# A change to a kernel

A Trainium2 kernel in raw Bass for eight cores. Each change is traced through the code before it is run; then its result is given, and at the end why.

## The inputs

From the reference program:

~~~python
D_MODEL = 1024
BATCH = 8
SEQ = 2048
DEPTH = 2
GRID_W = 64
CTX_LEN = 256
ROPE_THETA = 10000.0
EPS = 1e-6
Q_BLOCK = 128
MLA_HEADS = 8
MLA_Q_RANK = 256
MLA_KV_RANK = 128
MLA_NOPE = 64
MLA_ROPE = 32
MLA_V = 64
MLA_QK = MLA_NOPE + MLA_ROPE
NA_HEADS = 8
NA_HEAD_DIM = 64
NA_ROWS_MAX = 8
NA_COLS = 16
NA_DIM = NA_HEADS * NA_HEAD_DIM
GQA_HEADS = 8
GQA_KV_HEADS = 2
GQA_HEAD_DIM = 64
GQA_WINDOW = 128
DIFF_HEADS = 4
DIFF_HEAD_DIM = 64
FFN_HIDDEN = -(-8 * D_MODEL // (3 * 256)) * 256
EVEN_IN = [MLA_Q_RANK, MLA_KV_RANK, MLA_ROPE, NA_DIM, NA_DIM, NA_DIM]
EVEN_MIX = MLA_HEADS * MLA_V + NA_DIM
ODD_IN = [GQA_HEADS * GQA_HEAD_DIM, GQA_KV_HEADS * GQA_HEAD_DIM, GQA_KV_HEADS * GQA_HEAD_DIM,
          DIFF_HEADS * 2 * DIFF_HEAD_DIM, DIFF_HEADS * 2 * DIFF_HEAD_DIM, DIFF_HEADS * 2 * DIFF_HEAD_DIM]
ODD_MIX = GQA_HEADS * GQA_HEAD_DIM + DIFF_HEADS * 2 * DIFF_HEAD_DIM
def setup_inputs(seed: int = 0) -> dict:
    key = jax.random.key(seed)
    keys = list(jax.random.split(key, 48))
    def nrm(shape, s):
        return jax.random.normal(keys.pop(), shape, jnp.float32) * s
    def gain(n):
        return 1.0 + nrm((n,), 0.02)
    d = D_MODEL
    inp = {}
    inp['x'] = nrm((BATCH, SEQ, d), 1.0)
    inp['c'] = nrm((BATCH, d), 1.0)
    inp['ctx'] = nrm((BATCH, CTX_LEN, d), 1.0)
    inp['c_ctx'] = nrm((d,), 1.0)
    inp['l0_ada_w'] = nrm((d, 6 * d), 0.5 * d ** -0.5)
    inp['l0_ada_b'] = nrm((6 * d,), 0.02)
    inp['l0_norm1_g'] = gain(d)
    inp['l0_norm2_g'] = gain(d)
    inp['l0_w_in'] = nrm((d, sum(EVEN_IN)), d ** -0.5)
    inp['l0_mla_qa_g'] = gain(MLA_Q_RANK)
    inp['l0_mla_w_uq'] = nrm((MLA_Q_RANK, MLA_HEADS * MLA_QK), MLA_Q_RANK ** -0.5)
    inp['l0_mla_kva_g'] = gain(MLA_KV_RANK)
    inp['l0_mla_w_ukv'] = nrm((MLA_KV_RANK, MLA_HEADS * (MLA_NOPE + MLA_V)), MLA_KV_RANK ** -0.5)
    inp['l0_mla_qn_g'] = gain(MLA_QK)
    inp['l0_mla_kn_g'] = gain(MLA_QK)
    inp['l0_na_qn_g'] = gain(NA_HEAD_DIM)
    inp['l0_na_kn_g'] = gain(NA_HEAD_DIM)
    inp['l0_na_rpb'] = nrm((NA_HEADS, 2 * NA_ROWS_MAX - 1, 2 * NA_COLS - 1), 0.1)
    inp['l0_w_out'] = nrm((EVEN_MIX, d), EVEN_MIX ** -0.5)
    inp['l0_ffn_w_gate'] = nrm((d, FFN_HIDDEN), d ** -0.5)
    inp['l0_ffn_w_up'] = nrm((d, FFN_HIDDEN), d ** -0.5)
    inp['l0_ffn_w_down'] = nrm((FFN_HIDDEN, d), FFN_HIDDEN ** -0.5)
    inp['l1_ada_w'] = nrm((d, 6 * d), 0.5 * d ** -0.5)
    inp['l1_ada_b'] = nrm((6 * d,), 0.02)
    inp['l1_norm1_g'] = gain(d)
    inp['l1_norm2_g'] = gain(d)
    inp['l1_w_in'] = nrm((d, sum(ODD_IN)), d ** -0.5)
    inp['l1_gqa_qn_g'] = gain(GQA_HEAD_DIM)
    inp['l1_gqa_kn_g'] = gain(GQA_HEAD_DIM)
    inp['l1_gqa_sink'] = nrm((GQA_HEADS,), 0.5)
    inp['l1_diff_qn_g'] = gain(DIFF_HEAD_DIM)
    inp['l1_diff_kn_g'] = gain(DIFF_HEAD_DIM)
    inp['l1_diff_lq1'] = nrm((DIFF_HEAD_DIM,), 0.1)
    inp['l1_diff_lk1'] = nrm((DIFF_HEAD_DIM,), 0.1)
    inp['l1_diff_lq2'] = nrm((DIFF_HEAD_DIM,), 0.1)
    inp['l1_diff_lk2'] = nrm((DIFF_HEAD_DIM,), 0.1)
    inp['l1_diff_subln_g'] = gain(2 * DIFF_HEAD_DIM)
    inp['l1_w_out'] = nrm((ODD_MIX, d), ODD_MIX ** -0.5)
    inp['l1_ffn_w_gate'] = nrm((d, FFN_HIDDEN), d ** -0.5)
    inp['l1_ffn_w_up'] = nrm((d, FFN_HIDDEN), d ** -0.5)
    inp['l1_ffn_w_down'] = nrm((FFN_HIDDEN, d), FFN_HIDDEN ** -0.5)
    return inp
~~~

## The kernel

This version passes the check below. Parts that the changes do not touch are left out, as marked.

~~~python
import numpy as np
import concourse.bass as bass
import concourse.mybir as mybir
from concourse.bass_utils import run_bass_kernel_spmd
from concourse.alu_op_type import AluOpType as ALU
from contextlib import ExitStack
F32 = mybir.dt.float32
BF16 = mybir.dt.bfloat16
AF = mybir.ActivationFunctionType
AX = mybir.AxisListType
D = 1024
T = 2304
# ... lines 13 to 19 left out
CH = [(0, 512), (512, 512), (1024, 512), (1536, 512), (2048, 256)]
NOB = 18
PC, _n = {}, 0
for _k, _w in [('n10', 8), ('n20', 8), ('n11', 8), ('n21', 8), ('sub', 1), ('qa', 2), ('kva', 1), ('qnn', 1), ('qnr', 1), ('knn', 1), ('knr', 1),
               ('naq', 1), ('nak', 1), ('gq', 1), ('gk', 1), ('dq', 1), ('dk', 1), ('sink', 4), ('lam', 256), ('b0', 48), ('b1', 48), ('cv', 16)]:
# ... lines 25 to 32 stand in the diff
    def tab(h, rep):
        fr = (10000.0 ** (-np.arange(0, h, 2, dtype=np.float32) / np.float32(h))).astype(np.float32)
        ar = rows.astype(np.float32)[:, None] * fr[None, :]
# ... lines 36 to 39 left out
        return np.ascontiguousarray(np.stack([cos, sin], axis=1).astype(np.float32))
# ... lines 41 to 60 left out
def _view(a, off, dims):
    return bass.AP(a.tensor, a.offset + off, [list(a.ap[0])] + [list(x) for x in dims])
# ... lines 63 to 69 left out
    def up(self, key):
        assert key not in self.now, key
        self.n += self.step
        self.now[key] = self.n
        return self.step
    def __getitem__(self, key):
        return 1 if self.told is None else self.told[key]
def ring(items, n, base=0):
    return {it: (base + i % n, items[i - n] if i >= n else None) for i, it in enumerate(items)}
# ... lines 79 to 84 left out
def roped(st, it):
    return it[1] < 4 and (it[0] in ('kr', 'qr') or it[0] == 'hd' and st == 'P1')
def proj_items(st):
    o, out = ORD[st], []
# ... lines 89 to 103 stand in the diff
        if st == 'P0b':
            for j in range(4):
                out += [('hd', c, 'nq', j), ('hd', c, 'nk', j)] + v[j]
        else:
            w = [[('gv', c, t)] if t < ntile(c) else [] for t in range(4)]
            out += [('hd', c, 'gk', 0)]
# ... lines 110 to 135 stand in the diff
    out = [(m, 0, N, ()) for m in (16, 17)]
    if c == 4:
        return out
    if kind in ('mla', 'dif'):
# ... lines 140 to 167 left out
    for kind in kinds:
# ... lines 169 to 211 left out
def program(told):
    nc = bass.Bass("TRN2", target_bir_lowering=False)
    es = ExitStack()
    def din(name, shape):
        return nc.dram_tensor(name, list(shape), F32, kind="ExternalInput").ap()
    xin = din("xin", [8, 128, T])
    pcol_d = din("pcol", [128, NPC])
    mats_d = din("mats", [128, NMT])
# ... lines 220 to 225 left out
    ada_d = {l: din(f"ada{l}", [D, 6 * D]) for l in (0, 1)}
# ... lines 227 to 229 left out
    y_out = nc.dram_tensor("y", [8, 128, S], F32, kind="ExternalOutput").ap()
    X = {n: nc.dram_tensor(n, [8, 128, T], F32).ap() for n in ('x_mid0', 'x_l1', 'x_mid1')}
    X['xin'], X['y'] = xin, y_out
    HD = {n: nc.dram_tensor('h_' + n, [8, 128, T], BF16).ap() for n in ('n10', 'n20', 'n11', 'n21')}
# ... lines 234 to 240 stand in the diff
    lamt = sb("lamt", [128, 4])
    es_sink = sb("es_sink", [128, 4])
    subS = sb("subS", [128, 1])
# ... lines 244 to 246 left out
    pb = [ps[:, b * 512:(b + 1) * 512] for b in range(8)]
    pair = [ps[:, s * 1024:(s + 1) * 1024].rearrange("p (a n) -> p a n", a=2) for s in range(2)]
    def at(kb, free, dt=BF16):
        n = int(np.prod(free)) * (2 if dt == F32 else 1)
        o = int(kb * 512)
        assert o + n <= ARN, (kb, free)
        a = arena[:, o:o + n]
        if dt == F32:
            a = a.bitcast(F32)
        if len(free) == 2:
            a = a.rearrange("p (a b) -> p a b", a=free[0])
        elif len(free) == 3:
            a = a.rearrange("p (a b c) -> p a b c", a=free[0], b=free[1])
        return a
# ... lines 261 to 266 stand in the diff
    gq, gk, gv = at(13.5, (4, S)), at(45.5, (T,)), at(125, (18, 192))
    dq, dk, dv = at(29.5, (4, S)), at(99, (4, T)), at(171.5, (18, 512))
    mixA = at(99, (4, T))
    eb = at(125, (8 * 1472,))
# ... lines 271 to 277 stand in the diff
                    kro=[at(168 + 2 * i, (512,), F32) for i in range(2)], A=[at(172 + 2 * i, (512,), F32) for i in range(2)],
                    B=[at(176 + 2 * i, (512,), F32) for i in range(2)], R=[at(180 + 2 * i, (512,), F32) for i in range(4)],
                    cs=[at(188 + 4 * i, (2, 512), F32) for i in range(2)]),
        'P0b': dict(wi=at(153, (8, 1536)), h=[at(63 + 8 * i, (8, 512)) for i in range(2)], sq=[at(79 + i, (512,)) for i in range(6)],
                    R=[at(85 + 2 * i, (512,), F32) for i in range(4)], tab=[at(93, (1472,), F32), at(117, (1472,), F32)]),
        'P1': dict(wi=[at(149 + 4.5 * k, (2304,)) for k in range(5)] + [at(4.5 * k, (2304,)) for k in range(3)],
                   h=[at(56 + 8 * i, (8, 512)) for i in range(2)], sq=[at(50 + i, (512,)) for i in range(6)],
                   qb=[at(146 + i, (512,)) for i in range(2)], R=[at(72 + 2 * i, (512,), F32) for i in range(4)],
                   A=[at(132 + 2 * i, (512,), F32) for i in range(5)], B=[at(142 + 2 * i, (512,), F32) for i in range(2)],
                   cs=[(at(199, (512,), F32), at(201, (512,), F32)), (at(80, (512,), F32), at(190, (512,), F32))]),
# ... lines 288 to 294 stand in the diff
        'A0b': dict(PT=[at(a, (2, 512)) for a in (63, 65, 67, 69, 173, 175)], mixB=[at(71 + 4 * i, (4, 512)) for i in range(2)],
                    rc=[at(79 + 2 * i, (512,), F32) for i in range(2)], x=at(83, (8, 512), F32), h2=at(117, (8, 512)),
                    tmp=[at(193 + 2 * i, (512,), F32) for i in range(2)], R=at(197, (512,), F32), wo=at(177, (8, 1024))),
# ... lines 298 to 318 left out
    def sig(name, step=1):
        sigs[name] = Sig(nc, told, name, step)
        return sigs[name]
    CONST = sig('const', 16)
    MATS = sig('mats', 16)
# ... lines 324 to 330 stand in the diff
    FREE_D = [sig(f'free_d{b}') for b in range(8)]
    END = {n: sig('end_' + n) for n in ('pe', 'act', 'dve', 'pool', 'sp')}
    WGT = {n: sig('w_' + n, 16) for n in ('wi', 'wuq', 'wukv', 'wo', 'wg0', 'wg1', 'wg2', 'wg3', 'wu0', 'wu1', 'wu2', 'wu3', 'wd')}
    XT = sig('xt', 16)
    CS = [sig(f'cs{i}', 16) for i in range(2)]
    HL = [sig(f'hl{i}', 16) for i in range(2)]
    HST = [sig(f'hst{i}', 16) for i in range(2)]
# ... lines 338 to 340 left out
    VFILL = sig('vfill')
    XSQ = sig('xsq')
    SQ = sig('sq')
    QB = sig('qb')
    RS = sig('rs')
    NX = sig('nx')
# ... lines 347 to 352 stand in the diff
    RCD = sig('rcd')
    LND = sig('lnd')
    RCA = sig('rca')
# ... lines 356 to 371 left out
    def slot_of(st, c):
        return ORD[st].index(c) % 2
    def before(st, c, n=2):
        i = ORD[st].index(c)
        return ORD[st][i - n] if i >= n else None
# ... lines 377 to 384 stand in the diff
        return FREE_D[b].h, FREE_D[b][(st,) + it]
    def mix_of(st, g):
        if g[0] == 'dif':
            return MIX.h, MIX[(st,) + g]
        B = pv_bank(st, g)
# ... lines 390 to 400 left out
    def hd_out(it):
        t0, N = CH[it[1]]
# ... lines 403 to 405 left out
    def vout(st, it):
        m = CH[it[1]][0] // 128 + it[2]
        if it[0] == 'gv':
            return _view(gv, m * 192, [[128, 2], [1, 64]]), (2, 64)
        if st == 'P1':
            return dv[:, m, :], None
        v = vv if st == 'P0a' else nv
        return _view(v, m * 768, [[192, 4], [128, 2], [1, 64]]), (4, 2, 64)
    SLOT, PTS, PTP = {}, {}, {}
# ... lines 415 to 429 left out
    def prev_c(st, c, n=1):
# ... lines 431 to 435 left out
        if st in ('F0', 'F1'):
            return ('A0b', ORD['A0b'][-1]) if st == 'F0' else ('A1', ORD['A1'][-1])
        return None
    NX_OF = {'A0b': ('n20', 0, 2), 'A1': ('n21', 1, 2), 'F0': ('n11', 1, 1), 'P0a': ('n10', 0, 1)}
    def mods(st, c):
        _, l, n = NX_OF[st]
        s = 1 if c == 4 else 0
        o = 0 if n == 1 else 24
        return (lambda b: modA[l, n][:, b, s:s + 1]), (lambda b: mod[l][:, o + b, s:s + 1]), MODS[l, n]
    def pe(e):
        held = {}
        def fill(banks, key):
            seen = []
            for b in banks:
                if b in held and held[b] not in seen:
                    seen.append(held[b])
                    e.wait_ge(*freed(*held[b]))
# ... lines 453 to 459 stand in the diff
            q = (st,) + it
            b = PR[st]['q'][it][0]
            sl = slot_of(st, c)
            fill((b,), q)
            if kind in ('cq', 'ckv', 'kr'):
                col = {'cq': 128 * it[2], 'ckv': 256, 'kr': 384}[kind]
                e.wait_ge(WGT['wi'].h, WGT['wi'][st])
                e.wait_ge(H.h, H[st, c])
                for k in range(8):
                    ins = e.matmul(pb[b][:, 0:N], m['wi'][k][:, col:col + 128], m['h'][sl][:, k, 0:N], start=(k == 0), stop=(k == 7))
            elif kind in ('qr', 'qn'):
                col = 512 + it[2] * 128 if kind == 'qr' else it[2] * 128
                e.wait_ge(WGT['wuq'].h, WGT['wuq'][st])
                e.wait_ge(*fin_of(st, ('cq', c, 0)))
                e.wait_ge(*fin_of(st, ('cq', c, 1)))
# ... lines 475 to 496 left out
        def sums(st, it):
# ... lines 498 to 501 left out
            sl = slot_of(st, c)
            if it in PR[st]['ss']:
                b = PR[st]['ss'][it][0]
                sq = lambda i: m['sq'][PR[st]['sq'][i][0]][:, 0:N]
# ... lines 506 to 515 stand in the diff
                    ins = e.matmul(out, mt('one'), sq(it), start=False, stop=True)
                elif kind == 'ckv':
                    ins = e.matmul(out, mt('one'), sq(it), start=True, stop=True)
                elif kind == 'qn':
                    e.matmul(out, mt('blk'), sq(it), start=True, stop=False)
                    ins = e.matmul(out, mt('rs%d' % (it[2] % 2)), sq(('qr', c, it[2] // 2)), start=False, stop=True)
                elif kind == 'kn':
# ... lines 523 to 528 stand in the diff
            if roped(st, it):
                fill((7,), (q, 'rot'))
# ... lines 531 to 533 left out
        def ada(l, s, aw, b, key):
            fill((b,), key)
            e.wait_ge(CT.h, CT['c'])
            for j in range(4):
                for k in range(8):
                    ins = e.matmul(pb[b][:, 2 * j:2 * j + 2], aw[:, k, j * 128:(j + 1) * 128], cTb[:, 2 * k:2 * k + 2], start=(k == 0), stop=(k == 7))
            ins.then_inc(FULL[b].h, FULL[b].up(key))
        def scores(st, s):
# ... lines 542 to 545 left out
            sl = SLOT[key]
# ... lines 547 to 551 left out
            elif s[0] == 'op':
                c = s[1]
                t0, N = CH[c]
# ... lines 555 to 594 left out
        def values(st, s):
# ... lines 596 to 602 left out
            B = pv_bank(st, s[1:4])
# ... lines 604 to 624 left out
        def norm_sum(st, c, b, h):
            N = CH[c][1]
            fill((b,), (st, 'nss', c))
            e.wait_ge(XSQ.h, XSQ[st, c, 7 if st[0] == 'F' else 3])
# ... lines 629 to 631 left out
        for ph, st in enumerate(PHASES):
            begin(e, 'pe', ph)
# ... lines 634 to 642 stand in the diff
                        project(st, seq[i])
                    if i >= 2:
# ... lines 645 to 653 left out
            else:
                l = int(st[1])
                m = FM[l]
                for ci, c in enumerate(ORD[st]):
                    N = CH[c][1]
                    sl = slot_of(st, c)
# ... lines 660 to 673 left out
                    for d in range(8):
                        b = 4 + d % 4
                        fill((b,), (st, 'dn', c, d))
                        for f in range(NF):
                            if d == 0:
                                e.wait_ge(*hidden(st, c, f))
# ... lines 680 to 703 stand in the diff
            if kind in ('v', 'gv'):
                if (st, kind) != ('P1', 'v'):
                    e.wait_ge(VFILL.h, VFILL[st])
                out, shp = vout(st, it)
                src = pb[b]
                if shp == (2, 64):
                    src = src[:, 0:128].rearrange("p (j e) -> p j e", j=2)
                elif shp:
                    src = src.rearrange("p (a j e) -> p a j e", a=4, j=2)
                e.activation(out, src, AF.Copy).then_inc(FREE_A[b].h, FREE_A[b].up(q))
                return
# ... lines 715 to 721 stand in the diff
            else:
                i, pv = r['sq'][it]
                if pv:
                    pv = ss_of(pv)
                    b2 = r['ss'][pv][0]
                    e.wait_ge(FULL[b2].h, FULL[b2][(st,) + pv, 'ss'])
                e.activation(m['sq'][i][:, 0:N], pb[b][:, 0:N], AF.Square).then_inc(SQ.h, SQ.up(q))
            if roped(st, it):
                i, pv = r['qb'][it]
                if pv:
                    e.wait_ge(FULL[7].h, FULL[7][(st,) + pv, 'rot'])
                g = {'kr': 'knr', 'qr': 'qnr'}.get(kind) or HDOUT[it[2]][1]
                e.activation(m['qb'][i][:, 0:N], pb[b][:, 0:N], AF.Identity, scale=pc(g)).then_inc(QB.h, QB.up(q))
        def roots(st, it):
            r = PR[st]
            if it not in r['ss']:
                return
            kind, c = it[0], it[1]
# ... lines 740 to 751 stand in the diff
            e.activation(R, R, AF.Exp, scale=-0.5).then_inc(RS.h, RS.up(q))
        def step(st, s):
            key = (st,) + s
            m = AM[st]
            if s[0] == 'att':
                _, kind, c, g, i = s
                mk, lo, hi, _ = units(kind, c)[i]
                b = 2 * SLOT[key]
                pv = PTP[key]
                if pv:
                    e.wait_ge(PVD.h, PVD[pv])
# ... lines 763 to 765 left out
        def denominators(st, g):
# ... lines 767 to 770 left out
            B = pv_bank(st, g)
# ... lines 772 to 818 left out
        for ph, st in enumerate(PHASES):
# ... lines 820 to 889 left out
    def dve(e):
        stt = e.scalar_tensor_tensor
        def rope_cos(st, it):
# ... lines 893 to 895 left out
            t0, N = CH[c]
            m = PM[st]
            q = (st,) + it
            sl = slot_of(st, c)
            r = PR[st]
            b = r['q'][it][0]
            ro = roped(st, it)
            if kind == 'kr':
# ... lines 904 to 915 stand in the diff
                e.wait_ge(QB.h, QB[q])
                e.wait_ge(CS[sl].h, CS[sl][st, c])
# ... lines 918 to 921 left out
            ins.then_inc(FREE_D[b].h, FREE_D[b].up(q))
        def rope_sin(st, it):
# ... lines 924 to 929 left out
            i, pv = PR[st]['B'][it]
            if pv:
                e.wait_ge(PC_.h, PC_[(st,) + pv])
            e.wait_ge(FULL[7].h, FULL[7][q, 'rot'])
            e.tensor_tensor(m['B'][i][:, 0:N], pb[7][:, 0:N], m['cs'][slot_of(st, c)][1][:, 0:N], ALU.mult).then_inc(FREE_D[7].h, FREE_D[7].up((q, 'rot')))
# ... lines 935 to 955 stand in the diff
                if c2 is not None:
                    l2 = last_of(st, c2, ('qn',))
                    e.wait_ge(FULL[r['q'][l2][0]].h, FULL[r['q'][l2][0]][(st,) + l2])
                for j in range(2):
                    it2 = ('cq', c, j)
                    b = r['q'][it2][0]
                    stt(m['cqn'][sl][:, j, 0:N], pb[b][:, 0:N], pc('qa', j), R[:, 0:N], ALU.mult, ALU.mult).then_inc(FREE_D[b].h, FREE_D[b].up((st,) + it2))
                return
            if kind == 'ckv':
                if c2 is not None:
                    l2 = last_of(st, c2, ('kn', 'v'))
                    e.wait_ge(FULL[r['q'][l2][0]].h, FULL[r['q'][l2][0]][(st,) + l2])
# ... lines 968 to 973 left out
            elif roped(st, it):
                e.wait_ge(PC_.h, PC_[q])
                e.tensor_tensor(hd_out(it), m['A'][r['A'][it][0]][:, 0:N], R[:, 0:N], ALU.mult).then_inc(FIN.h, FIN.up(q))
                return
# ... lines 978 to 983 stand in the diff
                            _view(pcol[:, :], PC[f'b{l}'] + 4 * s, [[1, 4], [0, 2]]), ALU.add).then_inc(FREE_D[b].h, FREE_D[b].up(key))
            n = {3: 1, 9: 2}.get(s)
            if n:
                e.wait_ge(FREE_D[b].h, FREE_D[b][key])
                o = 8 if n == 1 else 32
                for t in range(2):
                    ins = stt(modA[l, n][:, :, t], mod[l][:, o:o + 8, t], 1.0, pc(f'n{n}{l}', 0, 8), ALU.add, ALU.mult)
                ins.then_inc(MODS.h, MODS.up((l, n)))
        def group(st, g):
            kind, c, h = g
            m = AM[st]
            t0, N = CH[c]
            tok = slice(t0, t0 + N)
            key = (st,) + g
            B = pv_bank(st, g)
# ... lines 999 to 1048 left out
        def mask(st, s):
# ... lines 1050 to 1053 left out
            for x in units(kind, c)[i][3]:
                if kind == 'na':
                    edge, p0, t0, n = x
# ... lines 1057 to 1063 left out
        def stream_norm(st, c, blocks, m):
            N = CH[c][1]
            A, _, ready = mods(st, c)
            e.wait_ge(RS.h, RS[st, 'res', c])
            pv = prior(st, c)
            for b in blocks:
                if b >= 2:
                    e.wait_ge(HB.h, HB[st, c, b - 2])
                elif pv:
                    e.wait_ge(HB.h, HB[pv + (6 + b,)])
                stt(m['tmp'][b % 2][:, 0:N], m['x'][:, b, 0:N], A(b), m['R'][:, 0:N], ALU.mult, ALU.mult).then_inc(NX.h, NX.up((st, c, b)))
        e.wait_ge(CONST.h, CONST['pcol'])
# ... lines 1076 to 1080 left out
        e.tensor_reduce(lamt[:, 0:2], lw[:, 0:128].rearrange("p (a b) -> p a b", a=2), AX.X, ALU.add).then_inc(LAMD.h, LAMD.up('dot'))
# ... lines 1082 to 1084 left out
        e.wait_ge(LAMD.h, LAMD['diff'])
        e.tensor_scalar(lamt[:, 0:1], lamt[:, 1:2], -LAM_INIT, None, ALU.add).then_inc(LAMD.h, LAMD.up('lam'))
        for ph, st in enumerate(PHASES):
# ... lines 1088 to 1101 stand in the diff
                        stream_norm('F0', ORD['F0'][-1], (2 * i - 14, 2 * i - 13), FM[0])
            elif st[0] == 'A':
                steps, late = AT[st]
# ... lines 1105 to 1107 left out
                for k in range(len(steps)):
# ... lines 1109 to 1114 left out
                    if s[0] == 'op':
                        _, c, j = s
# ... lines 1117 to 1149 left out
    def pool(e):
        mine = []
        def alone():
            if mine:
                e.wait_ge(*mine[-1])
        def done(s, key):
            mine.append((s.h, s[key]))
        def rope_sum(st, it):
# ... lines 1158 to 1165 left out
            e.wait_ge(FREE_D[b].h, FREE_D[b][q])
            e.wait_ge(FREE_D[7].h, FREE_D[7][q, 'rot'])
            alone()
            e.tensor_tensor(a[:, 0:N], a[:, 0:N], m['B'][PR[st]['B'][it][0]][:, 0:N], ALU.add).then_inc(PC_.h, PC_.up(q))
            done(PC_, q)
        def finish(st, it):
            kind, c = it[0], it[1]
            t0, N = CH[c]
            tok = slice(t0, t0 + N)
# ... lines 1175 to 1209 stand in the diff
            for b in blocks:
                e.wait_ge(NX.h, NX[st, c, b])
                e.tensor_scalar(h[:, b, 0:N], m['tmp'][b % 2][:, 0:N], Bc(b), None, ALU.add).then_inc(HB.h, HB.up((st, c, b)))
        def weights(dst, src, w, st, n):
            for k in range(n):
                e.dma_start(out=dst[k] if type(dst) is list else dst[:, k, :], in_=src[:, k, :]).then_inc(WGT[w].h, WGT[w].up(st if k == n - 1 else (st, k)))
        def ada(l, s, aw, i):
            src = ada_d[l].rearrange("(k p) n -> p k n", p=128)[:, :, s * 512:(s + 1) * 512]
            for k in range(8):
                e.dma_start(out=aw[:, k, :], in_=src[:, k, :]).then_inc(AW[i].h, AW[i].up((l, s) if k == 7 else (l, s, k)))
        def ffn_weights(l, names, wd):
            wgs = {'wg': wg_d, 'wu': wu_d}
            for w, gi in names:
                f0, n = FG[gi]
# ... lines 1224 to 1236 stand in the diff
            if st == 'P1':
                e.wait_ge(FULL[3].h, FULL[3]['F0', ORD['F0'][-1], NF - 1])
            if st[0] == 'P':
                ones = {'P0a': vv, 'P0b': nv, 'P1': gv}[st]
                e.memset(ones[:, :, 64:128] if st == 'P1' else ones[:, :, :, 64:128], 1.0).then_inc(VFILL.h, VFILL.up(st))
                seq = PR[st]['seq']
# ... lines 1243 to 1288 left out
    def sp(e):
        def chunk(src, c, b0=0, b1=8):
            t0, N = CH[c]
            return src.rearrange("k p t -> p k t")[:, b0:b1, t0:t0 + N]
        def load_x(st, c, x, src):
            e.dma_start(out=x[:, :, 0:CH[c][1]], in_=chunk(src, c)).then_inc(XT.h, XT.up((st, c)))
        def load_h(st, c, h, src):
            sl = slot_of(st, c)
            e.dma_start(out=h[sl][:, :, 0:CH[c][1]], in_=chunk(src, c)).then_inc(HL[sl].h, HL[sl].up((st, c)))
        def store_h(st, c, h, dst):
            sl = slot_of(st, c)
            e.dma_start(out=chunk(dst, c), in_=h[:, :, 0:CH[c][1]]).then_inc(HST[sl].h, HST[sl].up((st, c)))
        def load_cs(st, c):
            if c == 4:
                return
            t0, N = CH[c]
            sl = slot_of(st, c)
            c2 = before(st, c)
            if c2 is not None and c2 < 4:
                lr = [it for it in PR[st]['seq'] if it[1] == c2 and roped(st, it)][-1]
                e.wait_ge(FREE_D[7].h, FREE_D[7][(st,) + lr, 'rot'])
            for j in range(2):
                e.dma_start(out=PM[st]['cs'][sl][j][:, 0:N], in_=cs_d[st][:, j, t0:t0 + N]).then_inc(CS[sl].h, CS[sl].up((st, c) if j else (st, c, 0)))
        e.dma_start(out=pcol[:], in_=pcol_d).then_inc(CONST.h, CONST.up('pcol'))
        for ph, st in enumerate(PHASES):
            begin(e, 'sp', ph)
# ... lines 1315 to 1329 stand in the diff
                m = PM[st]
                tabs = [2, 2, 2, 2, 0] if st == 'P0b' else [0] * 5
                j = 0
                for k, c in enumerate(o):
                    c2 = before(st, c)
# ... lines 1335 to 1421 left out
def build():
    _, told = program({})
    nc, _ = program(told)
    return nc
_CACHE = {}
def _host_inputs(inputs):
# ... lines 1428 to 1431 left out
    pc = np.zeros((128, NPC), np.float32)
# ... lines 1433 to 1448 left out
    col('lam', np.repeat(np.concatenate([g('l1_diff_lq1'), g('l1_diff_lk1'), g('l1_diff_lq2'), g('l1_diff_lk2')])[None, :], 128, 0))
    col('b0', g('l0_ada_b').reshape(48, 128).T)
    col('b1', g('l1_ada_b').reshape(48, 128).T)
# ... lines 1452 to 1458 stand in the diff
    slots = [4 * q + s for q in range(2) for s in (0, 2, 1, 3)]
    uq = g('l0_mla_w_uq').reshape(256, 8, 96)
    wuq = np.concatenate([uq[:, :, 0:64].reshape(256, 512), uq[:, slots, 64:96].reshape(256, 256)], axis=1)
    ukv = g('l0_mla_w_ukv').reshape(128, 8, 128)
    wukv = np.concatenate([ukv[:, :, 0:64].reshape(128, 512), ukv[:, :, 64:128].reshape(128, 512)], axis=1)
# ... lines 1464 to 1487 left out
~~~

## The check

Each version is built for the chip and then run in the instruction-level simulator with its race detector on. The run must end, and the outputs must be finite and agree with the reference within bounds. A version can fail by a data race, a semaphore race, a deadlock, NaN or inf, wrong values, a read of memory that it has not written, or a refusal by the build. The simulator fills memory that was never written with NaN and refuses most reads of bytes that still belong to an earlier tile.

## Change 1, to the kernel above

~~~diff
--- before.py
+++ after.py
@@ -25,8 +25,9 @@
     PC[_k] = _n
     _n += _w
 NPC = _n
-MT = {k: i * 128 for i, k in enumerate(['one', 'blk', 'p64', 'p32', 'rs0', 'rs1', 'triA', 'triB'])}
+MT = {k: i * 128 for i, k in enumerate(['one', 'blk', 'p64', 'p32', 'rs0', 'rs1', 'triA', 'triB', 'b32', 'q0', 'q1'])}
 NMT = 128 * len(MT)
+NMK = 1024
 def _rope_tables():
     pos = np.arange(S)
     rows, cols = pos // GRID_W, pos % GRID_W
@@ -89,15 +90,25 @@
     if st == 'P0a':
         def front(c):
             return [('cq', c, 0), ('cq', c, 1), ('ckv', c, 0), ('kr', c, 0)]
-        out = [('nrm', o[0], 0)] + [('gap', 0, i) for i in range(4)] + front(o[0]) + [('nrm', o[1], 0)]
+        def sq(c):
+            return [('nsq', c, i) for i in range(4)]
+        def nb(c):
+            return [('nb', c, b) for b in range(8)]
+        def mixed(items, others):
+            r = []
+            for i, it in enumerate(items):
+                r += [it] + others[i:i + 1]
+            return r + others[len(items):]
+        out = sq(o[0]) + [('nrm', o[0], 0)] + [('gap', 0, i) for i in range(2)] + nb(o[0]) + [('gap', 0, i) for i in range(2, 5)]
+        out += front(o[0]) + sq(o[1]) + [('nrm', o[1], 0)]
         for k, c in enumerate(o):
             v = [[('v', c, t)] if t < ntile(c) else [] for t in range(4)]
-            out += [('qr', c, 0), ('qn', c, 0), ('qn', c, 1)] + v[0] + [('qr', c, 1), ('qn', c, 2), ('qn', c, 3)]
+            a = [('qr', c, 0), ('qn', c, 0), ('qn', c, 1), ('qp', c, 0)] + v[0] + [('qr', c, 1), ('qn', c, 2), ('qn', c, 3), ('qp', c, 1)] + v[1]
+            out += mixed(a, nb(o[k + 1]) if k + 1 < len(o) else [])
+            out += [('kn', c, 0), ('kn', c, 1), ('kp', c, 0)] + v[2]
             if k + 1 < len(o):
                 out += front(o[k + 1])
-            out += v[1] + [('kn', c, 0), ('kn', c, 1)] + v[2] + [('kn', c, 2), ('kn', c, 3)] + v[3]
-            if k + 2 < len(o):
-                out.append(('nrm', o[k + 2], 0))
+            out += mixed([('kn', c, 2), ('kn', c, 3), ('kp', c, 1)] + v[3], sq(o[k + 2]) + [('nrm', o[k + 2], 0)] if k + 2 < len(o) else [])
         return out
     for c in o:
         v = [[('v', c, t)] if t < ntile(c) else [] for t in range(4)]
@@ -110,26 +121,29 @@
             for j in range(4):
                 out += ([('hd', c, 'gq', j)] if c < 4 else []) + v[j] + ([('hd', c, 'dq', j)] if c < 4 else []) + w[j] + [('hd', c, 'dk', j)]
     return out
+NORM = ('nsq', 'nrm', 'nb', 'gap', 'qp', 'kp')
 def proj_rings(st):
     seq = proj_items(st)
     sel = lambda f: [it for it in seq if f(it)]
     ro = lambda it: roped(st, it)
-    r = dict(seq=seq, q=ring(sel(lambda it: it[0] not in ('nrm', 'gap')), 5))
-    ss = sel(lambda it: it[0] in ('nrm', 'ckv', 'qn', 'kn', 'hd') or it[0] == 'cq' and it[2] == 1)
+    r = dict(seq=seq, q=ring(sel(lambda it: it[0] not in NORM), 5))
+    ss = sel(lambda it: it[0] in ('nrm', 'ckv', 'qn', 'kn', 'qp', 'kp', 'hd') or it[0] == 'cq' and it[2] == 1)
     r['ss'] = ring(ss, 2, 5)
-    r['R'] = ring(ss, 4)
+    r['R'] = ring([it for it in ss if it[0] != 'nrm'], 4)
     r['sq'] = ring(sel(lambda it: it[0] in ('cq', 'ckv', 'qr', 'qn', 'kn', 'hd')), 6)
     r['qb'] = ring(sel(ro), 2)
     r['B'] = ring(sel(ro), 2)
+    r['pk'] = ring(sel(lambda it: it[0] in ('qp', 'kp')), 4)
     r['A'] = ring(sel(lambda it: it[0] == 'qr'), 2) if st == 'P0a' else ring(sel(ro), 5)
-    r['nrm'] = ring(sel(lambda it: it[0] == 'nrm'), 1)
     return r
 PR = {st: proj_rings(st) for st in ('P0a', 'P0b', 'P1')}
 def ss_of(it):
     if it[0] == 'cq':
         return ('cq', it[1], 1)
     if it[0] == 'qr':
-        return ('qn', it[1], 2 * it[2] + 1)
+        return ('qp',) + it[1:]
+    if it[0] in ('qn', 'kn'):
+        return ('qp' if it[0] == 'qn' else 'kp', it[1], it[2] // 2)
     return it
 def units(kind, c):
     N = CH[c][1]
@@ -234,7 +248,7 @@
     def sb(name, shape, dt=F32):
         return es.enter_context(nc.sbuf_tensor(name, list(shape), dt))
     pcol = sb("pcol_s", [128, NPC])
-    mats = sb("mats_s", [128, NMT], BF16)
+    mats = sb("mats_s", [128, NMK], BF16)
     cTb = sb("cTb", [128, 16], BF16)
     mod = {l: sb(f"mod{l}", [128, 48, 2]) for l in (0, 1)}
     modA = {(l, n): sb(f"modA{l}{n}", [128, 8, 2]) for l in (0, 1) for n in (1, 2)}
@@ -261,6 +275,8 @@
     def pc(name, i=0, w=1):
         return pcol[:, PC[name] + i:PC[name] + i + w]
     def mt(name, rows=slice(0, 128)):
+        if MT[name] >= NMK:
+            return PM['P0a']['mq'][rows, MT[name] - NMK:MT[name] - NMK + 128]
         return mats[rows, MT[name]:MT[name] + 128]
     q0, k0, vv = at(0, (8, S + 256)), at(36, (8, T)), at(72, (18, 4, 192))
     nk, nq, nv = at(0, (4, T)), at(18, (4, T)), at(36, (18, 4, 192))
@@ -271,7 +287,7 @@
     ebI = eb[:, 0:8 * 576].rearrange("p (h n) -> p h n", h=8)
     ebE = eb[:, 8 * 576:].rearrange("p (h n) -> p h n", h=8)
     PM = {
-        'P0a': dict(wi=at(99, (8, 512)), wuq=at(107, (2, 768)), wukv=at(110, (1024,)), x=at(112, (8, 512), F32), xsq=at(128, (8, 512)),
+        'P0a': dict(wi=at(99, (8, 512)), wuq=at(107, (2, 768)), wukv=at(110, (1024,)), x=at(112, (8, 512), F32), Rn=at(196, (512,), F32), pk=[at(128 + i, (512,)) for i in range(4)], mq=at(132, (384,)),
                     h=[at(136 + 8 * i, (8, 512)) for i in range(2)], sq=[at(152 + i, (512,)) for i in range(6)],
                     qb=[at(158 + i, (512,)) for i in range(2)], sqkr=[at(160 + i, (512,)) for i in range(2)],
                     cqn=[at(162 + 2 * i, (2, 512)) for i in range(2)], ckvn=[at(166 + i, (512,)) for i in range(2)],
@@ -288,7 +304,7 @@
     }
     PM['P0a']['cs'] = [(a[:, 0, :], a[:, 1, :]) for a in PM['P0a']['cs']]
     PM['P0a']['wi'], PM['P0b']['wi'] = ([PM[n]['wi'][:, k, :] for k in range(8)] for n in ('P0a', 'P0b'))
-    aw0 = [at(36 + 8 * i, (8, 512)) for i in range(4)]
+    aw0 = at(36, (8, 2048))
     AM = {
         'A0a': dict(PT=[at(a, (2, 512)) for a in (117, 119, 121, 123, 193, 195)], rc=[at(125 + 2 * i, (512,), F32) for i in range(2)],
                     aw=[at(129 + 8 * i, (8, 512)) for i in range(3)]),
@@ -324,7 +340,8 @@
     CT = sig('ct')
     LAMD = sig('lamd')
     LAMA = sig('lama')
-    AW = [sig(f'aw{i}', 16) for i in range(4)]
+    AW = [sig(f'aw{i}', 16) for i in range(3)]
+    AWK = [sig(f'awk{k}', 16) for k in range(8)]
     MODS = sig('mods')
     FULL = [sig(f'full{b}') for b in range(8)]
     FREE_A = [sig(f'free_a{b}') for b in range(8)]
@@ -347,6 +364,8 @@
     FIN = sig('fin')
     PC_ = sig('pcsum')
     PF = sig('pf')
+    XP = [sig(f'xp{i}', 16) for i in range(4)]
+    PK = [sig(f'pk{i}', 16) for i in range(4)]
     H = sig('h')
     PVD = sig('pvd')
     MSK = sig('msk')
@@ -377,8 +396,8 @@
     def last_of(st, c, kinds):
         return [it for it in PR[st]['seq'] if it[0] in kinds and it[1] == c][-1]
     def fin_of(st, it):
-        if it[0] == 'nrm':
-            return NX.h, NX[(st,) + it, 7]
+        if it[0] in ('qp', 'kp'):
+            return PF.h, PF[(st,) + it]
         if it[0] == 'hd' and roped(st, it):
             return FIN.h, FIN[(st,) + it]
         b = PR[st]['q'][it][0]
@@ -453,7 +472,7 @@
                 held[b] = (banks[0], key)
         def project(st, it):
             kind, c = it[0], it[1]
-            if kind in ('nrm', 'gap'):
+            if kind in NORM:
                 return
             t0, N = CH[c]
             m = PM[st]
@@ -506,10 +525,10 @@
                 out = pb[b][:, 0:N]
                 fill((b,), (q, 'ss'))
                 if kind == 'nrm':
-                    e.wait_ge(XSQ.h, XSQ[q])
+                    e.wait_ge(XSQ.h, XSQ[st, c, 3])
                     for k in range(8):
-                        ins = e.matmul(out, mt('one'), m['xsq'][:, k, 0:N], start=(k == 0), stop=(k == 7))
-                else:
+                        ins = e.matmul(out, mt('one'), m['h'][sl][:, k, 0:N], start=(k == 0), stop=(k == 7))
+                elif kind not in ('qp', 'kp'):
                     e.wait_ge(SQ.h, SQ[q])
                 if kind == 'cq':
                     e.matmul(out, mt('one'), sq(('cq', c, 0)), start=True, stop=False)
@@ -523,6 +542,14 @@
                     e.wait_ge(SQ.h, SQ[st, 'kr', c, 0])
                     e.matmul(out, mt('blk'), sq(it), start=True, stop=False)
                     ins = e.matmul(out, mt('one', slice(0, 32)), m['sqkr'][sl][0:32, 0:N], start=False, stop=True)
+                elif kind in ('qp', 'kp'):
+                    n = kind[0] + 'n'
+                    e.matmul(out, mt('q0'), sq((n, c, 2 * it[2])), start=True, stop=False)
+                    e.matmul(out, mt('q1'), sq((n, c, 2 * it[2] + 1)), start=False, stop=False)
+                    if kind == 'qp':
+                        ins = e.matmul(out, mt('b32'), sq(('qr', c, it[2])), start=False, stop=True)
+                    else:
+                        ins = e.matmul(out, mt('one', slice(0, 32)), m['sqkr'][sl][0:32, 0:N], start=False, stop=True)
                 elif kind == 'hd':
                     ins = e.matmul(out, mt('blk'), sq(it), start=True, stop=True)
                 ins.then_inc(FULL[b].h, FULL[b].up((q, 'ss')))
@@ -634,9 +661,14 @@
             if st[0] == 'P':
                 if st == 'P0a':
                     e.wait_ge(MATS.h, MATS['mats'])
-                    for s in range(4):
-                        e.wait_ge(AW[s].h, AW[s][0, s])
-                        ada(0, s, aw0[s], s, (st, 'ada', s))
+                    e.wait_ge(CT.h, CT['c'])
+                    fill((0,), (st, 'ada'))
+                    for k in range(8):
+                        e.wait_ge(AWK[k].h, AWK[k]['w'])
+                        for j in range(16):
+                            ins = e.matmul(pb[0][:, 2 * j:2 * j + 2], aw0[:, k, j * 128:(j + 1) * 128], cTb[:, 2 * k:2 * k + 2],
+                                           start=(k == 0 and j == 0), stop=(k == 7 and j == 15))
+                    ins.then_inc(FULL[0].h, FULL[0].up((st, 'ada')))
                 seq = PR[st]['seq']
                 for i in range(len(seq) + 2):
                     if i < len(seq):
@@ -680,24 +712,27 @@
                             ins = e.matmul(pb[b][:, 0:N], m['wd'][f][:, d * 128:(d + 1) * 128], m['act'][f][:, 0:N], start=(f == 0), stop=(f == NF - 1))
                         ins.then_inc(FULL[b].h, FULL[b].up((st, 'dn', c, d)))
             end(e, 'pe', ph)
-    SSN = {'nrm': D, 'cq': 256, 'ckv': 128, 'qn': 96, 'kn': 96, 'hd': 64}
+    SSN = {'nrm': D, 'cq': 256, 'ckv': 128, 'qn': 96, 'kn': 96, 'qp': 96, 'kp': 96, 'hd': 64}
     def act(e):
         def squares(st, it):
             kind, c = it[0], it[1]
-            if kind == 'gap':
+            if kind in ('nrm', 'nb', 'gap', 'qp', 'kp') or kind == 'v' and st == 'P0a':
                 return
             t0, N = CH[c]
             m = PM[st]
             q = (st,) + it
             sl = slot_of(st, c)
             r = PR[st]
-            if kind == 'nrm':
-                pv = r['nrm'][it][1]
-                if pv:
-                    b = r['ss'][pv][0]
-                    e.wait_ge(FULL[b].h, FULL[b][(st,) + pv, 'ss'])
-                e.wait_ge(XT.h, XT[st, c])
-                e.activation(m['xsq'][:, :, 0:N], m['x'][:, :, 0:N], AF.Square).then_inc(XSQ.h, XSQ.up(q))
+            if kind == 'nsq':
+                c2 = before(st, c)
+                e.wait_ge(XP[it[2]].h, XP[it[2]][st, c])
+                if it[2] == 0:
+                    if c2 is not None:
+                        kr = ('kr', c2, 0)
+                        e.wait_ge(FULL[r['q'][kr][0]].h, FULL[r['q'][kr][0]][(st,) + kr])
+                        e.wait_ge(HST[sl].h, HST[sl][st, c2])
+                bs = slice(2 * it[2], 2 * it[2] + 2)
+                e.activation(m['h'][sl][:, bs, 0:N], m['x'][:, bs, 0:N], AF.Square).then_inc(XSQ.h, XSQ.up(q[:1] + q[2:]))
                 return
             b = r['q'][it][0]
             e.wait_ge(FULL[b].h, FULL[b][q])
@@ -715,7 +750,7 @@
             if kind == 'kr':
                 c2 = before(st, c)
                 if c2 is not None:
-                    l2 = last_of(st, c2, ('kn',))
+                    l2 = last_of(st, c2, ('kp',))
                     b2 = r['ss'][l2][0]
                     e.wait_ge(FULL[b2].h, FULL[b2][(st,) + l2, 'ss'])
                 e.activation(m['sqkr'][sl][0:32, 0:N], pb[b][0:32, 0:N], AF.Square).then_inc(SQ.h, SQ.up(q))
@@ -740,12 +775,17 @@
             N = CH[c][1]
             q = (st,) + it
             b = r['ss'][it][0]
-            i, pv = r['R'][it]
-            R = PM[st]['R'][i][:, 0:N]
+            if kind == 'nrm':
+                R = PM[st]['Rn'][:, 0:N]
+                pv = before(st, c, 1)
+                if pv is not None:
+                    e.wait_ge(NX.h, NX[st, 'nb', pv, 7])
+                pv = None
+            else:
+                i, pv = r['R'][it]
+                R = PM[st]['R'][i][:, 0:N]
             if pv:
                 e.wait_ge(*fin_of(st, pv))
-                if pv[0] in ('qn', 'kn'):
-                    e.wait_ge(PF.h, PF[(st,) + pv])
             e.wait_ge(FULL[b].h, FULL[b][q, 'ss'])
             e.activation(R, pb[b][:, 0:N], AF.Ln, bias=EPS, scale=1.0 / SSN[kind]).then_inc(FREE_A[b].h, FREE_A[b].up((q, 'ss')))
             e.wait_ge(FREE_A[b].h, FREE_A[b][q, 'ss'])
@@ -904,12 +944,12 @@
                 out, g = m['kro'][sl], 'knr'
                 c2 = before(st, c)
                 if c2 is not None:
-                    e.wait_ge(PF.h, PF[(st,) + last_of(st, c2, ('kn',))])
+                    e.wait_ge(PF.h, PF[(st,) + last_of(st, c2, ('kp',))])
             else:
                 i, pv = r['A'][it]
                 out, g = m['A'][i], 'qnr' if kind == 'qr' else HDOUT[it[2]][1]
                 if pv and kind == 'qr':
-                    e.wait_ge(PF.h, PF[st, 'qn', pv[1], 2 * pv[2] + 1])
+                    e.wait_ge(PF.h, PF[(st, 'qp') + pv[1:]])
                 elif pv:
                     e.wait_ge(*fin_of(st, pv))
             if ro:
@@ -935,21 +975,21 @@
         def finish(st, it):
             kind, c = it[0], it[1]
             r = PR[st]
-            if it not in r['ss']:
-                return
             t0, N = CH[c]
-            tok = slice(t0, t0 + N)
             m = PM[st]
             q = (st,) + it
+            if kind == 'nb':
+                A, _, ready = mods(st, c)
+                b = it[2]
+                e.wait_ge(RS.h, RS[st, 'nrm', c, 0])
+                e.wait_ge(MODS.h, ready)
+                stt(m['x'][:, b, 0:N], m['x'][:, b, 0:N], A(b), m['Rn'][:, 0:N], ALU.mult, ALU.mult).then_inc(NX.h, NX.up(q))
+            if it not in r['ss'] or kind in ('nrm', 'qp', 'kp'):
+                return
+            tok = slice(t0, t0 + N)
             sl = slot_of(st, c)
             R = m['R'][r['R'][it][0]]
             e.wait_ge(RS.h, RS[q])
-            if kind == 'nrm':
-                A, _, ready = mods(st, c)
-                e.wait_ge(MODS.h, ready)
-                for b in range(8):
-                    stt(m['x'][:, b, 0:N], m['x'][:, b, 0:N], A(b), R[:, 0:N], ALU.mult, ALU.mult).then_inc(NX.h, NX.up((q, b)))
-                return
             b = r['q'][it][0]
             c2 = before(st, c)
             if kind == 'cq':
@@ -978,6 +1018,15 @@
             else:
                 ins = stt(hd_out(it), pb[b][:, 0:N], pc(HDOUT[it[2]][1]), R[:, 0:N], ALU.mult, ALU.mult)
             ins.then_inc(FREE_D[b].h, FREE_D[b].up(q))
+        def evacuate_v(st, it):
+            if it[0] != 'v' or st != 'P0a':
+                return
+            q = (st,) + it
+            b = PR[st]['q'][it][0]
+            out, _ = vout(st, it)
+            e.wait_ge(VFILL.h, VFILL[st])
+            e.wait_ge(FULL[b].h, FULL[b][q])
+            e.tensor_copy(out, pb[b].rearrange("p (a j e) -> p a j e", a=4, j=2)).then_inc(FREE_D[b].h, FREE_D[b].up(q))
         def modulation(l, s, b, key):
             e.wait_ge(FULL[b].h, FULL[b][key])
             e.tensor_tensor(mod[l][:, 4 * s:4 * s + 4, :], pb[b][:, 0:8].rearrange("p (j t) -> p j t", j=4),
@@ -1088,14 +1137,21 @@
             begin(e, 'dve', ph)
             if st[0] == 'P':
                 if st == 'P0a':
-                    for s in range(4):
-                        modulation(0, s, s, (st, 'ada', s))
+                    e.wait_ge(FULL[0].h, FULL[0][st, 'ada'])
+                    e.tensor_tensor(mod[0][:, 0:16, :], pb[0][:, 0:32].rearrange("p (j t) -> p j t", j=16),
+                                    _view(pcol[:, :], PC['b0'], [[1, 16], [0, 2]]), ALU.add).then_inc(FREE_D[0].h, FREE_D[0].up((st, 'ada')))
+                    e.wait_ge(FREE_D[0].h, FREE_D[0][st, 'ada'])
+                    for t in range(2):
+                        ins = stt(modA[0, 1][:, :, t], mod[0][:, 8:16, t], 1.0, pc('n10', 0, 8), ALU.add, ALU.mult)
+                    ins.then_inc(MODS.h, MODS.up((0, 1)))
                 seq = PR[st]['seq']
                 for i in range(len(seq) + 3):
                     if i < len(seq):
                         rope_cos(st, seq[i])
                     if 2 <= i < len(seq) + 2:
                         rope_sin(st, seq[i - 2])
+                    if 1 <= i <= len(seq):
+                        evacuate_v(st, seq[i - 1])
                     if i >= 3:
                         finish(st, seq[i - 3])
                     if st == 'P1' and 7 <= i < 11:
@@ -1175,35 +1231,30 @@
             m = PM[st]
             q = (st,) + it
             sl = slot_of(st, c)
-            if kind == 'nrm':
+            if kind == 'nb':
                 _, Bc, ready = mods(st, c)
+                b = it[2]
                 e.wait_ge(MODS.h, ready)
-                c2 = before(st, c)
-                if c2 is not None:
-                    kr = ('kr', c2, 0)
-                    e.wait_ge(FULL[PR[st]['q'][kr][0]].h, FULL[PR[st]['q'][kr][0]][(st,) + kr])
-                    e.wait_ge(HST[sl].h, HST[sl][st, c2])
+                e.wait_ge(NX.h, NX[q])
                 alone()
-                for b in range(8):
-                    e.wait_ge(NX.h, NX[q, b])
-                    ins = e.tensor_scalar(m['h'][sl][:, b, 0:N], m['x'][:, b, 0:N], Bc(b), None, ALU.add)
-                ins.then_inc(H.h, H.up((st, c)))
-                done(H, (st, c))
-            elif kind in ('qn', 'kn'):
+                key = (st, c) if b == 7 else (st, c, b)
+                e.tensor_scalar(m['h'][sl][:, b, 0:N], m['x'][:, b, 0:N], Bc(b), None, ALU.add).then_inc(H.h, H.up(key))
+                done(H, key)
+            elif kind in ('qp', 'kp'):
                 R = m['R'][PR[st]['R'][it][0]]
+                i, pv = PR[st]['pk'][it]
+                if pv:
+                    e.wait_ge(PK[i].h, PK[i][(st,) + pv])
                 e.wait_ge(RS.h, RS[q])
-                src = ('qr', c, it[2] // 2) if kind == 'qn' else ('kr', c, 0)
+                src = ('qr', c, it[2]) if kind == 'qp' else ('kr', c, 0)
                 if roped(st, src):
                     e.wait_ge(PC_.h, PC_[(st,) + src])
                 else:
                     e.wait_ge(*freed(PR[st]['q'][src][0], (st,) + src))
-                rp = m['A'][PR[st]['A'][src][0]] if kind == 'qn' else m['kro'][sl]
-                for j in range(2):
-                    r = slice(64 * j + 32 * (it[2] % 2), 64 * j + 32 * (it[2] % 2) + 32)
-                    alone()
-                    key = q if j else (q, 0)
-                    e.tensor_tensor((q0 if kind == 'qn' else k0)[64:96, 2 * it[2] + j, tok], rp[r, 0:N], R[r, 0:N], ALU.mult).then_inc(PF.h, PF.up(key))
-                    done(PF, key)
+                rp = m['A'][PR[st]['A'][src][0]] if kind == 'qp' else m['kro'][sl]
+                alone()
+                e.tensor_tensor(m['pk'][i][:, 0:N], rp[:, 0:N], R[:, 0:N], ALU.mult).then_inc(PF.h, PF.up(q))
+                done(PF, q)
         def stream_shift(st, c, blocks, m, h):
             N = CH[c][1]
             _, Bc, ready = mods(st, c)
@@ -1224,13 +1275,14 @@
                 weights(FM[l][w][gi], wgs[w][l].rearrange("(k p) n -> p k n", p=128)[:, :, f0 * 128:(f0 + n) * 128], f'{w}{gi}', f'F{l}', 8)
             if wd:
                 weights(FM[l]['wd'], wd_d[l].rearrange("(f p) n -> p f n", p=128), 'wd', f'F{l}', NF)
-        e.dma_start(out=mats[:], in_=mats_d).then_inc(MATS.h, MATS.up('mats'))
+        e.dma_start(out=mats[:], in_=mats_d[:, 0:NMK]).then_inc(MATS.h, MATS.up('kept'))
+        e.dma_start(out=PM['P0a']['mq'], in_=mats_d[:, NMK:NMT]).then_inc(MATS.h, MATS.up('mats'))
         for ph, st in enumerate(PHASES):
             begin(e, 'pool', ph)
             win = {l: win_d[l].rearrange("(k p) n -> p k n", p=128) for l in (0, 1)}
             if st == 'P0a':
-                for s in range(4):
-                    ada(0, s, aw0[s], s)
+                for k in range(8):
+                    e.dma_start(out=aw0[:, k, :], in_=ada_d[0][k * 128:(k + 1) * 128, 0:2048]).then_inc(AWK[k].h, AWK[k].up('w'))
                 weights(PM[st]['wi'], win[0][:, :, 0:512], 'wi', st, 8)
                 weights(PM[st]['wuq'], wuq_d.rearrange("(k p) n -> p k n", p=128), 'wuq', st, 2)
                 e.dma_start(out=PM[st]['wukv'], in_=wukv_d).then_inc(WGT['wukv'].h, WGT['wukv'].up(st))
@@ -1315,15 +1367,50 @@
             o = ORD[st]
             if st == 'P0a':
                 m = PM[st]
+                def place(it):
+                    kind, c, j = it
+                    t0, N = CH[c]
+                    i = PR[st]['pk'][it][0]
+                    e.wait_ge(PF.h, PF[(st,) + it])
+                    for n, h in enumerate((0, 2, 1, 3)):
+                        e.dma_start(out=(q0 if kind == 'qp' else k0)[64:96, 4 * j + h, t0:t0 + N], in_=m['pk'][i][32 * n:32 * n + 32, 0:N]
+                                    ).then_inc(PK[i].h, PK[i].up((st,) + it if n == 3 else (st,) + it + (n,)))
+                def load_part(k, j):
+                    t0, N = CH[o[k]]
+                    if k:
+                        e.wait_ge(H.h, H[(st, o[k - 1]) if j == 3 else (st, o[k - 1], 2 * j + 1)])
+                    e.dma_start(out=m['x'][:, 2 * j:2 * j + 2, 0:N], in_=chunk(xin, o[k], 2 * j, 2 * j + 2)).then_inc(XP[j].h, XP[j].up((st, o[k])))
+                def keep(k):
+                    e.wait_ge(H.h, H[st, o[k]])
+                    store_h(st, o[k], m['h'][slot_of(st, o[k])], HD['n10'])
+                for j in range(4):
+                    load_part(0, j)
+                load_cs(st, o[0])
+                load_cs(st, o[1])
+                for j in range(4):
+                    load_part(1, j)
+                keep(0)
                 for k, c in enumerate(o):
-                    if k:
-                        e.wait_ge(H.h, H[st, o[k - 1]])
-                    load_x(st, c, m['x'], xin)
-                    if k:
-                        store_h(st, o[k - 1], m['h'][slot_of(st, o[k - 1])], HD['n10'])
-                    load_cs(st, c)
-                e.wait_ge(H.h, H[st, o[-1]])
-                store_h(st, o[-1], m['h'][slot_of(st, o[-1])], HD['n10'])
+                    more = k + 2 < len(o)
+                    if more:
+                        load_part(k + 2, 0)
+                    place(('qp', c, 0))
+                    if more:
+                        load_part(k + 2, 1)
+                        load_part(k + 2, 2)
+                    place(('qp', c, 1))
+                    if more:
+                        load_part(k + 2, 3)
+                    if k + 1 < len(o):
+                        keep(k + 1)
+                    place(('kp', c, 0))
+                    if more:
+                        load_cs(st, o[k + 2])
+                    place(('kp', c, 1))
+                for it in PR[st]['pk']:
+                    if it[1] == o[-1]:
+                        i = PR[st]['pk'][it][0]
+                        e.wait_ge(PK[i].h, PK[i][(st,) + it])
                 for c in o[-2:]:
                     e.wait_ge(HST[slot_of(st, c)].h, HST[slot_of(st, c)][st, c])
             elif st[0] == 'P':
@@ -1452,7 +1539,8 @@
     kk = np.arange(128)[:, None]
     mm = np.arange(128)[None, :]
     mats = np.concatenate([np.ones((128, 128)), kk // 64 == mm // 64, kk == (mm ^ 16), kk == (mm ^ 8),
-                           kk // 32 == 2 * (mm // 64), kk // 32 == 2 * (mm // 64) + 1, mm <= kk, kk <= mm], axis=1).astype(np.float32)
+                           kk // 32 == 2 * (mm // 64), kk // 32 == 2 * (mm // 64) + 1, mm <= kk, kk <= mm, kk // 32 == mm // 32,
+                           (kk // 64 == mm // 64) & (mm // 32 % 2 == 0), (kk // 64 == mm // 64) & (mm // 32 % 2 == 1)], axis=1).astype(np.float32)
     w0, w1 = g('l0_w_in'), g('l1_w_in')
     kr = w0[:, 384:416]
     win0 = np.concatenate([w0[:, 0:384], kr, kr, kr, kr, w0[:, 416:]], axis=1)
~~~

### Trace

1. Hunks in order.
 - MT gains b32, q0 and q1 (NMT = 1408), and NMK = 1024 columns stay in `mats`.
 - P0a's sequence gets items nsq, nb, qp and kp. Rings: R without nrm, and `pk` of 4. `ss_of` sends qr/qn to qp and kn to kp.
 - P0a memory: `xsq` goes; `Rn` at 196, `pk` at 128..131, `mq` at 132. `aw0` becomes one (8, 2048) tile.
 - Signals: AW 4→3, new AWK[8], XP[4], PK[4]. `fin_of` handles qp/kp.
 - PE: nrm sums from `h`; qp/kp sums; a merged ada in bank 0.
 - ACT: squares go into `h`, v is skipped, `Rn` is used for nrm.
 - DVE: nb per block, `evacuate_v`, merged modulation. Pool: nb, and one full-width product into `pk`.
 - SP: `place`, `load_part`, `keep`. Host: three more matrices.

2. Space. x is 112–128, pk 128–132, mq 132–132.75, h 136–152, cs 188–196, Rn 196–198. P1 already places a tile at 201–203, so the arena reaches. aw0 is 8·2048·2 = 32 KiB, 36–68, inside k0 (36–72) and below vv at 72. The first k0 writes are DVE kn finishes, after DVE's own `e.wait_ge(FULL[0].h, ...)`, and SP places, which follow PF ← RS ← later PE work. No overlap in time.

3. Merged ada: 16 column pairs in one bank, k outermost. Does `start=(k == 0 and j == 0)` lose sums? The Trainium skill's PSUM page says a start clears the bits of the whole bank, and a later matmul without it overwrites where the bit is clear and adds where it is set. At k=0, j=0 clears; j=1..15 find clear bits and overwrite; k=1..7 add. One start only, so nothing is lost. AWK[k] each serves one DMA, value 16. The bias view `[[1, 16], [0, 2]]` starts at b0, covering the former s = 0..3. modA reads mod after a wait on FREE_D[0].

4. Matrices. mt('b32') has offset 1024 ≥ NMK, giving mq columns 0:128; q0 and q1 follow to 384. The host list has 11 blocks in MT order. MATS counts 16 then 32, and PE waits for 'mats' = 32. q0 sends rows 0–63 to outputs 0–31 and rows 64–127 to 64–95; q1 to 32–63 and 96–127. The 32-row blocks are therefore heads 0, 2, 1, 3, which matches `slots` and `enumerate((0, 2, 1, 3))` in `place`. b32 adds each rope block's own squares. kr is fourfold in win0, and the old product already read all four row blocks of kro.

5. Are squares still live when qp reads them? Ring of 6: cq0 cq1 ckv qr0 qn0 qn1 | qr1 qn2 qn3 kn0 kn1 cq0' | cq1' ckv' kn2 kn3 qr0' ... kn0 reuses qr0's slot and waits for qp0's 'ss' FULL; cq1' reuses qr1's and waits for qp1. Both stand well earlier in the sequence, so neither wait is circular. qp itself skips SQ, but PE waited SQ for the preceding qn (2j+1), whose square ACT made after qr's. sqkr's rewrite waits on kp's sum.

6. x and h lifetimes. nsq0 of o[2] waits XP[0], kr(o0)'s FULL (last reader of that h slot in front) and HST of o0. PE waits XSQ[st, c, 3], keyed by `q[:1] + q[2:]` = (st, c, i): match. The nrm sum reads h; Pool overwrites h only after NX ← RS ← that sum. DVE's in-place x write also follows RS, hence follows all squares. `load_part(k, j)` waits H for block 2j+1, or the plain (st, c) key at j=3, which Pool raises at b=7. Closed.

7. Rn: roots of nrm(o[k]) wait for NX of nb 7 of o[k-1], the last reader. The R ring waits `fin_of`: PF for qp/kp, FREE_D for the rest. The removed extra PF wait for qn/kn belonged to a Pool read that no longer exists. A waits on PF of qp with pv's indices, kro on PF of the last kp.

8. pk: each chunk gives qp0, qp1, kp0, kp1, so slots 0–3. Four DMAs raise PK[i] by 64; Pool waits for that total before rewriting. Could increments of two uses mix? The next four follow PF of the next use, itself after the wait. The closing loop of SP waits all four slots of o[-1], covering every placed byte before the phase ends.

9. Deadlock, SP order. Before the loop: load parts of o0, both cs, parts of o1 (H of o0), keep(0). Pool's nb(o0) needs MODS and, through NX, RS of nrm; three gaps stand after nb7, so DVE's finish at lag 3 meets nb7 before rope_cos reaches the front. Trip 0: load_part(2,0) needs H[o1,1]; nb1 stands before qp0. load_part(2,3) needs all nb(o1), whose RS came from nrm(o1) before qr0. ACT then meets nsq3(o2) after kp1; SP's earlier waits are PF of qp0 and qp1, far back.

10. Middle trip k=1: load_part(3,0) waits H[o2,1] from nb(o2) in o1's block; nsq(o3) comes later. Pool's qp0(o1) needs PK of qp0(o0), which SP issues after H[o1,1], earlier on Pool. Last trip: no loads, four places, then the final waits. keep(4) was issued at k=3. No cycle appears.

11. v on DVE: `tensor_copy` from PSUM to the same strided bf16 view ACT used, after VFILL and FULL, raising FREE_D. The body of `freed` is left out, as are the A0a uses of AW; neither decides on printed lines. Pool operands are SBUF only, starting at partition 0. SP DMAs do not cast (bf16 to bf16, F32 to F32).

12. Nothing found fails. The riskiest new access is the square written into h[sl] two chunks on; the HST and kr FULL waits of nsq close it. Next is q0/k0 rows by DMA, closed by the final PK waits. The version is expected to pass, with some doubt over the unseen `freed`.

Verdict before the run: it passes the check (chance of passing: 82 in 100).

### Result

The version passed the check. It also gave the right result on a Trainium2 chip.

## Why change 1 passed

A near version failed with a semaphore race:

~~~text
SemaphoreRace: Activation (I-16677) waits for semaphore $159 xt >= 16, which can be met by SP (I-26629) (incremented it to 16) and also by SP (I-26632) (incremented it to 64): on hardware the wait may pass after either.
~~~

From that version to this one:

~~~diff
--- before.py
+++ after.py
@@ -365,4 +365,5 @@
     PC_ = sig('pcsum')
     PF = sig('pf')
+    XP = [sig(f'xp{i}', 16) for i in range(4)]
     PK = [sig(f'pk{i}', 16) for i in range(4)]
     H = sig('h')
@@ -725,6 +726,5 @@
             if kind == 'nsq':
                 c2 = before(st, c)
-                for j in range(it[2] + 1):
-                    e.wait_ge(XT.h, XT[st, c, j])
+                e.wait_ge(XP[it[2]].h, XP[it[2]][st, c])
                 if it[2] == 0:
                     if c2 is not None:
@@ -1380,5 +1380,5 @@
                     if k:
                         e.wait_ge(H.h, H[(st, o[k - 1]) if j == 3 else (st, o[k - 1], 2 * j + 1)])
-                    e.dma_start(out=m['x'][:, 2 * j:2 * j + 2, 0:N], in_=chunk(xin, o[k], 2 * j, 2 * j + 2)).then_inc(XT.h, XT.up((st, o[k], j)))
+                    e.dma_start(out=m['x'][:, 2 * j:2 * j + 2, 0:N], in_=chunk(xin, o[k], 2 * j, 2 * j + 2)).then_inc(XP[j].h, XP[j].up((st, o[k])))
                 def keep(k):
                     e.wait_ge(H.h, H[st, o[k]])
~~~

The place most easily broken is the counting of the four part loads of `x`. In the first chunk `load_part(0, j)` has no wait (`if k:`), so four DMAs are in flight together. Each now raises its own semaphore, `XP[j].up((st, o[k]))`, and ACT's square of part j waits `XP[it[2]].h, XP[it[2]][st, c]`. The next raise of XP[j] comes only after a wait on H for block 2j+1 of the chunk before, which follows NX, RS, the nrm sum and all four squares. So a value of 16 has one source.

In the near version all four loads raised `xt`, and ACT waited `XT[st, c, j]` in turn. The message says the wait for 16 could be met by I-26629 or by I-26632, the increment to 64; their numbers and totals are those of the first and the fourth of four consecutive raises of 16, which are the loads of parts 0 and 3 of the first chunk. The rule is in the Trainium skill's DMA page: two DMAs in flight on one semaphore can fill each other's count, so each in-flight slot needs its own. The loop `for j in range(it[2] + 1)`, which makes a later part wait for the lower totals first, did not help, since the wait for 16 itself stayed ambiguous.

The trace in hindsight. Step 6 used the XP waits ("nsq0 of o[2] waits XP[0]") but never asked why the four loads have four semaphores, the point on which the near version failed; step 8 asked that of PK only. In step 8 the four DMAs of one `place` do share PK[i], but the only waits are for their full total, which closes it.

Step 7's "FREE_D for the rest" does not hold for all of P1: in P1 `fin_of` returns FIN for a roped `hd`. That branch is unchanged, so the conclusion stands.

Step 11 rested on the left-out `freed`; the pass settles that doubt.

To carry over. When one load is split into several DMAs that are in flight together, check that each part waited for separately has its own semaphore, and that its next increment is ordered after the wait on the last one, or after the last one itself.
